# A change to a kernel

A Trainium2 kernel in Tile. Each change is traced through the code before it is run; then its result is given, and at the end why.

## The inputs

From the reference program:

~~~python
D_MODEL = 2048
BATCH = 1
SEQ = 1024
DEPTH = 1
DEC_BATCH = 8
DEC_SEQ = 8
PAST_LEN = 2048
PAGE_SIZE = 128
HEAD_DIM = 64
ROT_DIM = HEAD_DIM // 4
ROPE_THETA = 500000.0
BLK = 128
A_WINDOW = 128
A_Q_HEADS = 16
A_KV_HEADS = 2
A_GROUP = A_Q_HEADS // A_KV_HEADS
B_PAIRS = ((128, 1), (512, 4), (2048, 16))
B_Q_HEADS = 8
B_KV_HEADS = 4
B_GROUP = B_Q_HEADS // B_KV_HEADS
A_WIDTH = A_Q_HEADS * HEAD_DIM
B_WIDTH = B_Q_HEADS * HEAD_DIM
A_KV_WIDTH = A_KV_HEADS * HEAD_DIM
B_KV_WIDTH = B_KV_HEADS * HEAD_DIM
SIZES = ([A_WIDTH, A_KV_WIDTH, A_KV_WIDTH, A_WIDTH]
         + [B_WIDTH, B_KV_WIDTH, B_KV_WIDTH] * len(B_PAIRS)
         + [B_WIDTH, D_MODEL, D_MODEL])
IN_WIDTH = sum(SIZES)
SPLIT_POINTS = tuple(int(c) for c in np.cumsum(SIZES)[:-1])
SCALE = HEAD_DIM ** -0.5
DN_ALPHA = (2 * DEPTH) ** 0.25
DN_BETA = (8 * DEPTH) ** -0.25
LN_EPS = 1e-5
kernel_name = 'hybrid_gated_swa_dilated_step'
_drawn_inputs = setup_inputs
def setup_inputs(seed: int = 0) -> dict:
    key = jax.random.key(seed)
    ks = jax.random.split(key, 16)
    f32 = jnp.float32
    nrm = lambda k, shape: jax.random.normal(k, shape, f32)
    la = min(A_WINDOW, PAST_LEN)
    lb = [min(w, PAST_LEN) for w, _ in B_PAIRS]
    return {
        'x_prompt': nrm(ks[0], (BATCH, SEQ, D_MODEL)),
        'x_sample': nrm(ks[1], (DEC_BATCH, DEC_SEQ, D_MODEL)),
        'cache_a_kv': nrm(ks[2], (DEPTH, DEC_BATCH, la, 2, A_KV_HEADS, HEAD_DIM)),
        'cache_b0_kv': nrm(ks[3], (DEPTH, DEC_BATCH, lb[0], 2, B_KV_HEADS, HEAD_DIM)),
        'cache_b1_kv': nrm(ks[4], (DEPTH, DEC_BATCH, lb[1], 2, B_KV_HEADS, HEAD_DIM)),
        'cache_b2_kv': nrm(ks[5], (DEPTH, DEC_BATCH, lb[2], 2, B_KV_HEADS, HEAD_DIM)),
        'w_in': nrm(ks[6], (DEPTH, D_MODEL, IN_WIDTH)) * D_MODEL ** -0.5,
        'b_in': nrm(ks[7], (DEPTH, IN_WIDTH)) * 0.02,
        'sink_a': nrm(ks[8], (DEPTH, A_Q_HEADS)) * 0.5,
        'w_br_a': nrm(ks[9], (DEPTH, A_WIDTH, D_MODEL)) * (A_WIDTH ** -0.5 * DN_BETA),
        'w_br_b': nrm(ks[10], (DEPTH, B_WIDTH, D_MODEL)) * (B_WIDTH ** -0.5 * DN_BETA),
        'w_out': nrm(ks[11], (DEPTH, D_MODEL, D_MODEL)) * (D_MODEL ** -0.5 * DN_BETA),
        'ln_g': 1.0 + 0.02 * nrm(ks[12], (DEPTH, D_MODEL)),
        'ln_b': 0.02 * nrm(ks[13], (DEPTH, D_MODEL)),
    }
def setup_inputs(seed=0):
    import zlib
    import numpy as np
    out = dict(_drawn_inputs(seed))
    spreads = {}
    factors = {'b_in': 2.744,
     'sink_a': 8.0,
     'w_br_a': 3.591,
     'w_br_b': 4.508,
     'w_out': 2.808,
     'ln_g': 2.906,
     'ln_b': 2.776}
    for name, (base, spread) in spreads.items():
        noise = np.random.default_rng([zlib.crc32(name.encode()), seed]).standard_normal(out[name].shape)
        drawn = base * np.exp(spread * noise) if base else spread * noise
        out[name] = __import__('jax').numpy.asarray(drawn.astype(out[name].dtype))
    for name, factor in factors.items():
        out[name] = (out[name] * factor).astype(out[name].dtype)
    return out
~~~

## The kernel

This version passes the check below. Parts that the changes do not touch are left out, as marked.

~~~python
import math
from contextlib import ExitStack
import numpy as np
import concourse.bass as bass
import concourse.tile as tile
from concourse import mybir
from concourse._compat import with_exitstack
F32 = mybir.dt.float32
F32R = mybir.dt.float32r
U32 = mybir.dt.uint32
AF = mybir.ActivationFunctionType
ALU = mybir.AluOpType
AX = mybir.AxisListType
PSUM = bass.MemoryType.PSUM
RED = bass.bass_isa.ReduceOp
P = 128
DM = 2048
KT = DM // P
NT = 1024
NB = 8
NQ = 8
NS = NB * NQ
T = NT + NS
PAST = 2048
HD = 64
ROT = 16
THETA = 500000.0
DILS = (1, 4, 16)
WINS = (128, 512, 2048)
XA = 5
NV = 1536
CHUNKS = ((0, 384), (384, 768), (768, T))
ALPHA = 2.0 ** 0.25
EPS = 1e-5
NPAIR = 20
NKV = 14
BIG = -1.0e30
FT = (
    [("q", i, 1) for i in range(8)] + [("k", 0, 1), ("v", 0, 1)] + [("z", i, 1) for i in range(8)]
)
for _g, _d in enumerate(DILS):
    FT += [("q", 8 + 4 * _g + i, _d) for i in range(4)]
    FT += [("k", 1 + 2 * _g + i, _d) for i in range(2)]
    FT += [("v", 1 + 2 * _g + i, _d) for i in range(2)]
FT += [("z", 8 + i, 1) for i in range(4)] + [("g", i, 1) for i in range(32)]
ORDER = [9] + [n for n, f in enumerate(FT) if f[0] in "qkv" and n != 9]
ORDER += [n for k in "zg" for n, f in enumerate(FT) if f[0] == k]
class Weights:
    def __init__(self, nc, srcs):
        self.nc, self.srcs = nc, srcs
        self.loaded = self.split_n = 0
        self.raw, self.parts = {}, {}
    def use(self, pool, raws, parts):
        self.pool, self.raws, self.n, self.bufs = pool, raws, parts, parts
    def load_to(self, n):
        while self.loaded < min(n, len(self.srcs)):
            i = self.loaded
            raw = self.pool.tile([P, 1024], F32, tag="wraw", name="wraw", bufs=self.raws)
            src = self.srcs[i]
            if isinstance(src, tuple):
                for j in range(2):
                    self.nc.sync.dma_start(out=raw[:, 512 * j:512 * (j + 1)], in_=src[j])
            else:
                self.nc.sync.dma_start(out=raw, in_=src)
            self.raw[i] = raw
            self.loaded += 1
    def split_to(self, n):
        while self.split_n < min(n, 2 * len(self.srcs)):
            i = self.split_n
            self.load_to(i // 2 + 1)
            raw = self.raw[i // 2][:, (i % 2) * 512:(i % 2 + 1) * 512]
            hi = self.pool.tile([P, 512], F32R, tag="whi", name="whi", bufs=self.bufs)
            lo = self.pool.tile([P, 512], F32R, tag="wlo", name="wlo", bufs=self.bufs)
            self.nc.scalar.copy(hi, raw)
            self.nc.vector.tensor_tensor(out=lo, in0=raw, in1=hi.bitcast(F32), op=ALU.subtract)
            self.parts[i] = (hi, lo)
            self.split_n += 1
            if i % 2:
                del self.raw[i // 2]
    def get(self, i):
        self.split_to(i + 1)
        return self.parts.pop(i)
    def ahead(self, i):
        self.split_to(i + self.n - 1)
        self.load_to(self.split_n // 2 + self.raws - 1)
@with_exitstack
def layer_kernel(ctx: ExitStack, tc: tile.TileContext, A, O, S):
    nc = tc.nc
    const = ctx.enter_context(tc.tile_pool(name="const", bufs=1))
    ps = ctx.enter_context(tc.tile_pool(name="ps", bufs=4, space=PSUM))
    bias = const.tile([P, 78], F32, tag="bias", name="bias")
    ident = const.tile([P, P], F32, tag="ident", name="ident")
    masks = const.tile([P, 4, P], F32, tag="masks", name="masks")
    sink8 = const.tile([P, 16], F32, tag="sink8", name="sink8")
    sinkr = const.tile([P, 2], F32, tag="sinkr", name="sinkr")
    def psd():
        return ps.tile([P, 512], F32, tag="d", name="psd")
    def psa():
        return ps.tile([P, 512], F32, tag="a", name="psa")
    srcs = [tuple(A["w_in"][n, :, 512 * h:512 * (h + 1)] for n in ORDER[:2]) for h in range(4)]
    srcs += [A["w_in"][n, :, 1024 * h:1024 * (h + 1)] for n in ORDER[2:] for h in range(2)]
    for _ in CHUNKS:
        srcs += [A["w_br"][i] for i in range(24)]
        srcs += [A["w_out"][n, i] for n in range(4) for i in range(KT // 2)]
    W = Weights(nc, srcs)
    later, now = [], [0]
    def after(n, f):
        later.append((now[0] + n, f))
    def tick():
        now[0] += 1
        for x in [x for x in later if x[0] <= now[0]]:
            later.remove(x)
            x[1]()
    class Beside:
        def __init__(self, gen, rate):
            self.gen, self.rate, self.acc = gen, rate, 0.0
        def tick(self):
            tick()
            self.acc += self.rate
            while self.acc >= 1:
                self.acc -= 1
                r = next(self.gen, None)
                if r is not None:
                    self.rate = r
        def end(self):
            for _ in self.gen:
                pass
    xhi, xlo = [], []
    def in_proj(batches, g0, evac, tick):
        for fts in batches:
            def product(w, i, c, k):
                a, b = CHUNKS[c]
                h, l = (t[:, k % 4 * P:(k % 4 + 1) * P] for t in w)
                o = pts[i][c][:, :b - a]
                nc.tensor.matmul(o, lhsT=h, rhs=xhi[k][:, a:b], start=(k == 0), stop=False)
                nc.tensor.matmul(o, lhsT=h, rhs=xlo[k][:, a:b], start=False, stop=False)
                nc.tensor.matmul(o, lhsT=l, rhs=xhi[k][:, a:b], start=False, stop=(k == KT - 1))
            for kg in range(4):
                if kg == 0:
                    pts = [[psa() if i == 1 and c else psd() for c in range(3)] for i in range(len(fts))]
                if kg == 0 and g0 == 0:
                    ws = [W.get(i) for i in range(2)]
                    g0 = 2
                    for k in range(4):
                        for i in range(2):
                            for c in range(3):
                                product(ws[i], i, c, k)
                        tick()
                    continue
                for i, ft in enumerate(fts):
                    if g0 < 6:
                        next_x(2)
                        W.load_to(4)
                    W.ahead(g0)
                    if g0 == 5:
                        constants()
                    w = W.get(g0)
                    g0 += 1
                    for c, (a, b) in enumerate(CHUNKS):
                        for k in range(4 * kg, 4 * kg + 4):
                            product(w, i, c, k)
                        if kg == 3:
                            evac(ft, c, a, b, pts[i][c])
                        tick()
    ls, xa, xb = ExitStack(), ExitStack(), ExitStack()
    W.use(ls.enter_context(tc.tile_pool(name="w", bufs=1)), 2, 4)
    xpools = [xa.enter_context(tc.tile_pool(name="xa", bufs=1, reuse_waits="tile")),
              xb.enter_context(tc.tile_pool(name="xb", bufs=1, side="right"))]
    with tc.tile_pool(name="qp", bufs=2, side="right") as qp:
        cost = qp.tile([P, T], F32, tag="cost", name="cost", bufs=1)
        sint = qp.tile([P, T], F32, tag="sint", name="sint", bufs=1)
        todo, raws = list(range(KT)), {}
        def load_x():
            k = todo.pop(0)
            raws[k] = qp.tile([P, T], F32, tag="kv", name="xraw", bufs=3)
            nc.sync.dma_start(out=raws[k], in_=A["xT"][k])
        def split_x():
            k = len(xhi)
            raw = raws.pop(k)
            hi = xpools[k >= XA].tile([P, T], F32R, tag=f"xhi{k}", name=f"xhi{k}")
            lo = xpools[k >= XA].tile([P, T], F32R, tag=f"xlo{k}", name=f"xlo{k}")
            nc.scalar.copy(hi, raw)
            nc.vector.tensor_tensor(out=lo, in0=raw, in1=hi.bitcast(F32), op=ALU.subtract)
            xhi.append(hi)
            xlo.append(lo)
        def next_x(n=1):
            for _ in range(n):
                split_x()
                if todo:
                    load_x()
        def constants():
            nc.sync.dma_start(out=bias, in_=A["b_in"])
            for t, n in ((cost, "cost"), (sint, "sint"), (ident, "ident"), (masks, "masks")):
                nc.sync.dma_start(out=t, in_=A[n])
            nc.sync.dma_start(out=sink8, in_=A["sink"].partition_broadcast(P))
            nc.sync.dma_start(out=sinkr[:, 0:1], in_=A["sinkr"])
            after(6, lambda: nc.vector.tensor_scalar(out=sink8, in0=sink8, scalar1=8.0, scalar2=None, op0=ALU.mult))
            after(6, lambda: nc.vector.tensor_scalar(out=sinkr[:, 1:2], in0=sinkr[:, 0:1], scalar1=8.0, scalar2=None,
                                                     op0=ALU.mult))
        load_x()
        W.load_to(1)
        load_x()
        load_x()
        for k in range(8):
            next_x()
            W.split_to((1, 2, 2, 2, 3, 4, 4, 4)[k])
            W.load_to(1 + (k > 1) + (k > 5))
        SWAP = [i + 8 if i % 16 < 8 else i - 8 for i in range(32)]
        held = {}
        def cm(t, dil, a, b):
            if dil == 1:
                return t[:, a:b]
            return t[:, :NT].rearrange("p (c j) -> p j c", c=dil)[:, a // dil:b // dil, :]
        def nat(t, dil, n):
            return t[:, :n] if dil == 1 else t[:, :n].rearrange("p (j c) -> p j c", c=dil)
        def evac_qkv(ft, c, a, b, pt):
# ... lines 217 to 220 left out
            if kind == "v":
                if c == 0:
                    held["f"] = qp.tile([P, T], F32, tag="kv", name="kvf", bufs=3)
                f = held["f"]
                nc.scalar.activation(cm(f, dil, a, e), nat(pt, dil, m), AF.Identity, bias=bcol)
                if e < b:
                    nc.scalar.activation(f[:, NT:], pt[:, m:n], AF.Identity, bias=bcol)
                    after(2, lambda: store_kv(1, idx, dil, f))
                    for h in range(2):
                        after(2 + h, lambda h=h: split_v(idx, f, h))
                return
            raw = qp.tile([P, 384], F32, tag="raw", name="raw")
            sw = qp.tile([P, 384], F32, tag="sw", name="sw")
            nc.scalar.activation(raw[:, :n], pt[:, :n], AF.Identity, bias=bcol)
            nc.vector.stream_shuffle(sw[:, :n], raw[:, :n], SWAP)
            nc.vector.tensor_mul(raw[:, :n], raw[:, :n], cost[:, a:b])
            nc.vector.tensor_mul(sw[:, :n], sw[:, :n], sint[:, a:b])
            if c == 0:
                held["hi"] = qp.tile([P, NT], F32R, tag="hi", name="qhi", bufs=1)
                held["lo"] = qp.tile([P, NT], F32R, tag="lo", name="qlo", bufs=1)
                if kind == "k":
                    held["f"] = qp.tile([P, T], F32, tag="kv", name="kvf", bufs=3)
            hi, lo, f = held["hi"], held["lo"], held.get("f")
            if kind == "q":
                nc.vector.tensor_add(raw[:, :n], raw[:, :n], sw[:, :n])
# ... lines 246 to 251 left out
            def split():
                nc.scalar.copy(cm(hi, dil, a, e), src)
                nc.vector.tensor_tensor(out=cm(lo, dil, a, e), in0=src, in1=cm(hi, dil, a, e).bitcast(F32),
                                        op=ALU.subtract)
                if e < b:
                    after(3, store)
# ... lines 258 to 273 left out
        def store_kv(kv, idx, dil, f):
            g, i = (0, 0) if idx == 0 else (1 + (idx - 1) // 2, (idx - 1) % 2)
            w = min(NT, 128 if g == 0 else WINS[g - 1])
            j = NT // dil
            nc.gpsimd.dma_start(
                out=O[f"kv{g}"][kv, i].rearrange("p (c j) -> p c j", c=dil),
                in_=f[:, :NT].rearrange("p (c j) -> p c j", c=dil)[:, :, j - w // dil:])
            nc.gpsimd.dma_start(out=O[f"kvs{g}"][kv, i], in_=f[:, NT:])
        def split_v(idx, f, half):
            pt = psa()
            for j in range(4):
                blk = 4 * half + j
                nc.tensor.transpose(pt[:, j * P:(j + 1) * P], f[:, blk * P:(blk + 1) * P], ident)
            v = pt.rearrange("p (j h d) -> p j h d", j=4, h=2)
            vs = qp.tile([P, 4, 2, 2, HD], F32R, tag="kv", name="vs", bufs=3)
            nc.scalar.copy(vs[:, :, :, 0], v)
            nc.vector.tensor_tensor(out=vs[:, :, :, 1], in0=v, in1=vs[:, :, :, 0].bitcast(F32), op=ALU.subtract)
            def store():
                for h in range(2):
                    nc.gpsimd.dma_start(
                        out=S["vs"][2 * idx + h, :, 4 * half:4 * half + 4],
                        in_=vs[:, :, h].rearrange("p j s d -> p j (s d)").bitcast(F32))
            after(1, store)
            if half:
                return
            pt = psa()
            nc.tensor.transpose(pt[:NS, :P], f[:, NT:], ident)
            sv = qp.tile([NS, P], F32, tag="sv", name="sv")
            nc.scalar.copy(sv, pt[:NS, :P])
            nc.gpsimd.dma_start(out=S["sv"][idx], in_=sv)
        copies = []
        for g in range(4):
# ... lines 306 to 308 left out
            for b in range(NB):
                for r in range(0, n, step):
                    copies.append((g, b, r, min(n, r + step)))
        def tick_q():
            tick()
            if copies and now[0] > 30 and now[0] % 4 == 0:
                g, b, r, e = copies.pop(0)
                nc.gpsimd.dma_start(out=O[f"c{g}"][b, r:e], in_=A[f"c{g}"][b, NQ + r:NQ + e])
        in_proj([ORDER[:2]] + [[ft] for ft in ORDER[2:34]], 0, evac_qkv, tick_q)
        while later or copies:
            tick_q()
    def attention():
        units = attention_units()
        loads = {}
        pool = tc.tile_pool(name="ap", bufs=2, side="right", reuse_waits="tile")
        ap = pool.__enter__()
        def once(key, f):
            if key not in loads:
                loads[key] = f()
            return loads[key]
        def load_k(u):
            kv, lo, n = u["kv"], u["lo"], u["hi"] - u["lo"]
            k = ap.tile([P, 2, 384], F32R, tag="k12", name="k12")
            nc.sync.dma_start(out=k[:, :, :n].bitcast(F32),
                              in_=S["ks"][kv, :, :, lo:lo + n].rearrange("t p c -> p t c"))
            return k
        def load_v(u):
            v = ap.tile([P, 3, P], F32R, tag="vst", name="vst", bufs=3)
            lo, hi = u["lo"] // P, u["hi"] // P
            nc.sync.dma_start(out=v[:, :hi - lo].bitcast(F32), in_=S["vs"][u["kv"], :, lo:hi])
            return v
        def load_q(u):
            q = ap.tile([P, 2, 256], F32R, tag="qst", name="qst")
            c = 256 * (u["qb"] // 2)
            nc.sync.dma_start(out=q.bitcast(F32), in_=S["qs"][u["pair"], :, :, c:c + 256].rearrange("h p c -> p h c"))
            return q
        def at_load(u):
            u["k"] = once(("k", u["kv"], u["lo"], u["hi"]), lambda: load_k(u))
            u["q"] = once(("q", u["pair"], u["qb"] // 2), lambda: load_q(u))
        def at_scores(u):
            kbs = u["kbs"]
            n = len(kbs)
            u["v"] = once(("v", u["kv"], u["lo"], u["hi"]), lambda: load_v(u))
            sc = psa()
            q = u["q"][:, :, P * (u["qb"] % 2):P * (u["qb"] % 2 + 1)]
            for j, (kb, _) in enumerate(kbs):
                c = P * kb - u["lo"]
                for t in range(2):
                    nc.tensor.matmul(sc[:, 256 * j:256 * (j + 1)], lhsT=u["k"][:, t, c:c + P], rhs=q,
                                     start=(t == 0), stop=(t == 1))
            s = ap.tile([P, 3, 256], F32, tag="s", name="s", bufs=3)
            u["s"] = s
            sv = s.rearrange("p j (h q) -> p j h q", h=2)
            scv = sc.rearrange("p (j h q) -> p j h q", j=2, h=2)
            top = s[:, 2]
            if u["A"] and n == 2:
                nc.scalar.copy(top, sc[:, 256:512])
                nc.vector.copy_predicated(sv[:, 2], masks[:, 3:4].bitcast(U32).to_broadcast([P, 2, P]), scv[:, 0])
            elif n == 2:
                nc.vector.tensor_tensor(
                    out=sv[:, :2], in0=scv, in1=masks[:, 0:2].unsqueeze(2).to_broadcast([P, 2, 2, P]), op=ALU.add)
                nc.vector.tensor_max(top, s[:, 0], s[:, 1])
            else:
                mi = kbs[0][1]
                nc.vector.tensor_tensor(
                    out=sv[:, 1], in0=scv[:, 0], in1=masks[:, mi:mi + 1].to_broadcast([P, 2, P]), op=ALU.add)
                top = s[:, 1]
            u["md"] = ap.tile([P, 2, 256], F32, tag="md", name="md", bufs=3)
            nc.gpsimd.partition_all_reduce(u["md"][:, 0], top, P, RED.max)
# ... lines 378 to 390 left out
        def at_store(u):
            p, c = u["pair"], slice(P * u["qb"], P * (u["qb"] + 1))
            nc.sync.dma_start(out=S["md"][2 * p:2 * p + 2, :, c].rearrange("h i q -> i h q").unsqueeze(0),
                              in_=u["md"][0:1].rearrange("o i (h q) -> o i h q", h=2))
        def at_split(u):
            s, n = u["s"], len(u["kbs"])
            if u["A"] and n == 2:
                sv = s.rearrange("p j (h q) -> p j h q", h=2)
                nc.vector.tensor_mul(sv[:, 0], sv[:, 2], masks[:, 3:4].to_broadcast([P, 2, P]))
                nc.vector.tensor_sub(s[:, 1], s[:, 2], s[:, 0])
            w = slice(0, 2) if n == 2 else slice(1, 2)
            ph = ap.tile([P, 2, 256], F32R, tag="ph", name="ph")
            pl = ap.tile([P, 2, 256], F32R, tag="pl", name="pl")
            nc.scalar.copy(ph[:, w], s[:, w])
            nc.vector.tensor_sub(pl[:, w], s[:, w], ph[:, w].bitcast(F32))
            u["ph"], u["pl"] = ph, pl
        def at_values(u):
# ... lines 408 to 414 left out
            t = ap.tile([HD, 256], F32, tag="pvl", name="pvl", bufs=1)
            o = ap.tile([HD, 256], F32, tag="num", name="num")
# ... lines 417 to 445 left out
    def decode_a():
        with tc.tile_pool(name="da", bufs=1, side="right", reuse_waits="tile") as dp:
            kt = dp.tile([P, NB, P], F32, tag="kt", name="kt")
            v = dp.tile([P, NB, P], F32, tag="v", name="v")
            qst = dp.tile([P, 8, NS], F32, tag="qst", name="qst")
            qbd = dp.tile([P, NB, P], F32, tag="qbd", name="qbd")
            knew = dp.tile([P, NS], F32, tag="knew", name="knew")
            vnew = dp.tile([NQ, NB, P], F32, tag="vnew", name="vnew")
            mk = dp.tile([P, 136], F32, tag="mk", name="mk")
            s = dp.tile([P, NB, 136], F32, tag="s", name="s")
            pt = dp.tile([P, NB, P], F32, tag="pt", name="pt")
            ptn = dp.tile([NQ, NB, P], F32, tag="ptn", name="ptn")
            st = dp.tile([P, 4, NB], F32, tag="st", name="st")
            nc.sync.dma_start(out=kt, in_=A["kta"].rearrange("b p k -> p b k"))
            nc.sync.dma_start(out=v, in_=A["va"].rearrange("b p k -> p b k"))
            nc.sync.dma_start(out=mk, in_=A["mska"])
# ... lines 462 to 501 left out
            o = dp.tile([P, NB, P], F32, tag="kt", name="o")
            ot = dp.tile([P, 8, NS], F32, tag="qst", name="ot")
            for h in range(2):
                pa, pn = psa(), psa()
                for j in range(4):
                    b = 4 * h + j
# ... lines 508 to 540 left out
    qbd = None
    def queries_b():
        nonlocal qbd
        qbd = dq.tile([P, 3, NB, 2, 32], F32, tag="qbd", name="qbd")
        qst = dq.tile([P, 6, 2, NS], F32, tag="qst", name="qst")
# ... lines 546 to 559 left out
    def decode_b():
        with tc.tile_pool(name="db", bufs=1, side="right", reuse_waits="tile") as dp:
            knew = dp.tile([P, 3, 2, NS], F32, tag="knew", name="knew")
            mk = dp.tile([P, 672], F32, tag="mk", name="mk")
            nc.gpsimd.dma_start(out=mk, in_=A["mskb"])
            nc.gpsimd.dma_start(out=knew.rearrange("p g i t -> p (g i) t"), in_=S["sk"][1:7].rearrange("i p t -> p i t"))
            so = dp.tile([P, 2, 2, NS], F32, tag="so", name="so")
            COLS = [P] + 6 * [2 * P]
            todo = [(q, i) for q in range(NB // 2) for i in range(14)]
            tiles = {}
            def get(q, i):
                n = todo.index((q, i))
                for q_, i_ in todo[n:n + 3]:
                    if (q_, i_) not in tiles:
                        t = dp.tile([P, 2, 2, 256], F32, tag="kv", name="kv", bufs=3)
                        j, w = i_ % 7, COLS[i_ % 7]
                        for h in range(2):
                            if i_ < 7:
                                c = sum(COLS[:j])
                                nc.gpsimd.dma_start(out=t[:, h, :, :w], in_=A["ktb"][2 * q_ + h, :, :, c:c + w])
                            else:
                                nc.gpsimd.dma_start(out=t[:, h, :w // P], in_=A["vb"][2 * q_ + h, :, 2 * j - (j > 0):2 * j + 1])
                        tiles[q_, i_] = t
                return tiles[q, i]
# ... lines 584 to 586 left out
            for quad in range(NB // 2):
                bs = (2 * quad, 2 * quad + 1)
                s = dp.tile([P, 1688], F32, tag="s", name="s")
                st = dp.tile([P, 16], F32, tag="st", name="st", bufs=2)
                vnew = dp.tile([24, 2, 256], F32, tag="vnew", name="vnew", bufs=1)
# ... lines 592 to 632 left out
                ptn = dp.tile([24, P], F32, tag="ptn", name="ptn")
                ps_ = []
                def transposes(gi):
                    pa = psa()
                    p = dp.tile([P, 2, P], F32, tag="pt", name="pt", bufs=2)
                    w = COLS[gi] // P
                    for j in range(w):
                        c = starts[2 * gi - (gi > 0) + j]
                        nc.tensor.transpose(pa[:, P * j:P * (j + 1)], s[:, c:c + P], ident)
                    if gi == 0:
                        nc.tensor.transpose(pa[:24, P:2 * P], s[:, 128:152], ident)
                        nc.scalar.copy(ptn, pa[:24, P:2 * P])
                    nc.scalar.copy(p[:, :w], pa[:, :P * w].rearrange("p (b k) -> p b k", k=P))
                    ps_.append(p)
                transposes(0)
                yield
                for gi in range(7):
# ... lines 650 to 652 left out
                    ROWS = [(j, kp, 64 * j + 32 * kp) for j in range(2) for kp in range(2)]
# ... lines 654 to 666 left out
                o = dp.tile([P, P], F32, tag="o", name="o")
# ... lines 668 to 682 left out
    def weights_a():
        ma = dq.tile([P, P], F32, tag="ma", name="ma")
        da = dq.tile([P, P], F32, tag="da", name="da")
        for i, t in enumerate((ma, da)):
            nc.gpsimd.dma_start(out=t, in_=S["md"][:16, i].rearrange("h (b q) -> h b q", q=P))
        yield
        nc.scalar.activation(ma, ma, AF.Exp, bias=sinkr[:, 0:1], scale=-0.125)
        nc.vector.tensor_add(da, da, ma)
        nc.vector.reciprocal(out=da, in_=da)
        after(1, lambda: nc.sync.dma_start(out=S["wa"].rearrange("h (b q) -> (h b) q", q=P), in_=da))
    def weights_b(mp):
        m3, d3 = (mp.tile([32, 3, 256], F32, tag=x, name=x, bufs=1) for x in "md")
        top = mp.tile([32, 256], F32, tag="top", name="top", bufs=1)
        m, d = ([t[:, g] for g in range(3)] for t in (m3, d3))
        def by(t, g):
            return t.rearrange("h (c j) -> h j c", c=DILS[g])
        def na(t, g):
            return t.rearrange("h (j c) -> h j c", c=DILS[g])
# ... lines 701 to 712 left out
        for _ in range(4):
# ... lines 714 to 732 left out
    def merge():
        with tc.tile_pool(name="mp", bufs=1, side="right", reuse_waits="tile") as mp:
# ... lines 735 to 737 left out
            def load(i, g):
                num = mp.tile([P, T], F32, tag="num" if g else "o", name="num", bufs=1 if g else 2)
                w = mp.tile([P, NT], F32, tag="w", name="w", bufs=2)
                n = NT if g else T
                nc.sync.dma_start(out=num[:, :n], in_=S["num"][i + 4 * g, :, :n])
                src = S["wa"][2 * i:2 * i + 2] if i < 8 else S["wb"][g, 2 * (i - 8):2 * (i - 7)]
                for h in range(2):
                    nc.gpsimd.dma_start(out=w[HD * h:HD * (h + 1)], in_=src[h].partition_broadcast(HD))
                if g == 0:
                    zs[i] = mp.tile([P, T], F32, tag="z", name="z", bufs=2)
                    nc.gpsimd.dma_start(out=zs[i], in_=S["z"][i])
                got[i, g] = num, w
            def add(i, g):
                num, w = got[i, g]
                o = got[i, 0][0]
                if g == 0:
                    nc.vector.tensor_mul(o[:, :NT], o[:, :NT], w)
                    return
                nv = num[:, :NT].rearrange("p (c j) -> p j c", c=DILS[g])
                wv = w.rearrange("p (j c) -> p j c", c=DILS[g])
                nc.vector.tensor_mul(wv, nv, wv)
                nc.vector.tensor_add(o[:, :NT], o[:, :NT], w)
            def gate(i, half):
                c = slice(T // 2 * half, T // 2 * (half + 1))
                o, z = got[i, 0][0], zs[i]
                sg = mp.tile([P, T // 2], F32, tag="sg", name="sg")
                nc.scalar.activation(sg, z[:, c], AF.Sigmoid)
                nc.vector.tensor_mul(z[:, c], z[:, c], sg)
                nc.vector.tensor_mul(z[:, c], z[:, c], o[:, c])
# ... lines 767 to 791 left out
    def beside():
        nonlocal dq
        yield RATES[0]
        yield from attention()
        yield RATES[1]
        with tc.tile_pool(name="dq", bufs=1, side="right", reuse_waits="tile") as dq:
            qb, wa = queries_b(), weights_a()
            next(qb)
            next(wa)
            yield from decode_a()
            yield from qb
            yield from wa
            yield from decode_b()
        yield RATES[2]
        yield from merge()
    dq = None
    yt = {}
    def load_y(part, k):
        a, b = CHUNKS[part]
        yt[k] = ypool.tile([P, 2, 384], F32R, tag=f"y{k}", name=f"y{k}")
        nc.sync.dma_start(out=yt[k][:, 1, :b - a].bitcast(F32), in_=S["y"][k, :, a:b])
    def split_y(part, k):
        a, b = CHUNKS[part]
        hi, lo = yt[k][:, 0, :b - a], yt[k][:, 1, :b - a]
        nc.scalar.copy(hi, lo.bitcast(F32))
        nc.vector.tensor_tensor(out=lo, in0=lo.bitcast(F32), in1=hi.bitcast(F32), op=ALU.subtract)
    def load_g(ft, a, b):
        ga = gp.tile([P, 384], F32, tag="ga", name="ga")
        gb = gp.tile([P, 384], F32, tag="gb", name="gb")
        nc.sync.dma_start(out=ga[:, :b - a], in_=S["zg"][ft, :, a:b])
        nc.sync.dma_start(out=gb[:, :b - a], in_=S["zg"][16 + ft, :, a:b])
        return ga, gb
    ypool = gp = nxt = None
    rest = ORDER[34:]
    end = now[0] + 12 * len(rest)
    bg = Beside(beside(), 1.0)
    def tick_rest():
        nonlocal ypool, gp, nxt
        bg.tick()
        if now[0] == end - 6:
            bg.end()
            xa.close()
            ypool = ls.enter_context(tc.tile_pool(name="y", bufs=1, reuse_waits="tile"))
            gp = ls.enter_context(tc.tile_pool(name="gp", bufs=2, reuse_waits="tile"))
            for k in range(12):
                load_y(0, k)
                after(1 + k // 3, lambda k=k: split_y(0, k))
            nxt = load_g(0, *CHUNKS[0])
    with tc.tile_pool(name="zp", bufs=2, side="right") as zp:
        def evac_z(ft, c, a, b, pt):
            z = zp.tile([P, 384], F32, tag="z", name="z")
            nc.scalar.activation(z[:, :b - a], pt[:, :b - a], AF.Identity, bias=bias[:, ft:ft + 1])
            dst = S["z" if FT[ft][0] == "z" else "zg"][FT[ft][1], :, a:b]
            after(1, lambda: nc.sync.dma_start(out=dst, in_=z[:, :b - a]))
        in_proj([[ft] for ft in rest], 34 * 4, evac_z, tick_rest)
        while later:
            tick()
    xb.close()
    W.use(ctx.enter_context(tc.tile_pool(name="w2", bufs=1, side="right", reuse_waits="tile")), 3, 6)
    mpool = ctx.enter_context(tc.tile_pool(name="m", bufs=1, side="right", reuse_waits="tile"))
    hp = ctx.enter_context(tc.tile_pool(name="hp", bufs=1, side="right", reuse_waits="tile"))
    lng = hp.tile([P, DM], F32, tag="lng", name="lng")
    lnb = hp.tile([P, DM], F32, tag="lnb", name="lnb")
    after(20, lambda: nc.sync.dma_start(out=lng, in_=A["ln_g"].partition_broadcast(P)))
    after(25, lambda: nc.sync.dma_start(out=lnb, in_=A["ln_b"].partition_broadcast(P)))
    epst = hp.tile([P, 1], F32, tag="eps", name="eps")
    nc.vector.memset(epst, EPS)
    def norm_start(v):
        nc.vector.reciprocal(out=v[:, 2:3], in_=v[:, 2:3])
        nc.vector.scalar_tensor_tensor(out=v[:, 3:4], in0=v[:, 0:1], scalar=-1.0, in1=v[:, 2:3],
                                       op0=ALU.mult, op1=ALU.mult)
    def norm_pool(h, v, a, b):
        h = h[:, a:b]
        nc.scalar.activation(h, h, AF.Identity, bias=v[:, 3:4], scale=v[:, 2:3])
        nc.gpsimd.tensor_mul(h, h, lng[:h.shape[0], a:b])
        nc.gpsimd.tensor_add(h, h, lnb[:h.shape[0], a:b])
    def norm_scale(h, v, a, b):
        h = h[:, a:b]
        nc.vector.scalar_tensor_tensor(out=h, in0=h, scalar=v[:, 0:1], in1=lng[:h.shape[0], a:b],
                                       op0=ALU.subtract, op1=ALU.mult)
    def norm_shift(h, v, a, b):
        h = h[:, a:b]
        nc.vector.scalar_tensor_tensor(out=h, in0=h, scalar=v[:, 2:3], in1=lnb[:h.shape[0], a:b],
                                       op0=ALU.mult, op1=ALU.add)
    def norm_vector(h, v, a, b):
        norm_scale(h, v, a, b)
        norm_shift(h, v, a, b)
    gi = 78 * 4
    for part, (a, b) in enumerate(CHUNKS):
        last = part == len(CHUNKS) - 1
        n = b - a
        tiles = [(t, min(P, b - t)) for t in range(a, b, P)]
        m = mpool.tile([P, KT, 768], F32R, tag="m", name="m")
        for ft in range(KT):
# ... lines 886 to 914 left out
        for i, (t, c) in enumerate(tiles):
            h = hp.tile([P, DM], F32, tag=f"h{i}", name=f"h{i}")
# ... lines 917 to 922 left out
        if last:
# ... lines 924 to 926 left out
            W.use(ctx.enter_context(tc.tile_pool(name="w3", bufs=1, reuse_waits="tile")), 3, KT)
            W.n = 6
        stats = [hp.tile([P, 4, 6], F32, tag=f"stats{i}", name=f"stats{i}") for i in range(len(tiles))]
        mv = hp.tile([P, 16], F32, tag="mv", name="mv")
        m4 = mv.rearrange("p (i f) -> p i f", f=4)[:, :len(tiles)]
        nc.vector.memset(mv, 1.0)
        def out_proj(i, k, pt, whi, wlo):
            t, c = tiles[i]
            st, en = k == 0, k == KT - 1
            if c == P:
                h, l = (m[:, k, j + t - a:j + t - a + P] for j in (0, 384))
                nc.tensor.matmul(pt, lhsT=h, rhs=whi, start=st, stop=False)
                nc.tensor.matmul(pt, lhsT=l, rhs=whi, start=False, stop=False)
                nc.tensor.matmul(pt, lhsT=h, rhs=wlo, start=False, stop=en)
            else:
                hl = m[:, k, t - a:t - a + 2 * c]
                nc.tensor.matmul(pt, lhsT=hl, rhs=whi, start=st, stop=False)
                nc.tensor.matmul(pt, lhsT=hl, rhs=wlo, start=False, stop=en)
        def evac_out(i, nq, pt):
            c = tiles[i][1]
            hv = hs[i][:c, 512 * nq:512 * (nq + 1)]
            if c < P:
                lo = hp.tile([NS, 512], F32, tag="lo", name="lo")
                nc.scalar.copy(lo, pt[c:])
            nc.vector.scalar_tensor_tensor(out=hv, in0=hv, scalar=ALPHA, in1=pt[:c], op0=ALU.mult, op1=ALU.add)
            if c < P:
                nc.vector.tensor_add(hv, hv, lo)
            nc.vector.bn_stats(out=stats[i][:c, nq], in_=hv)
            if nq == 3:
                nc.vector.bn_aggr(out=mv[:c, 4 * i:4 * i + 2], in_=stats[i][:c])
# ... lines 957 to 1003 left out
RATES = (1.0, 1.15, 0.9)
def attention_units():
    units = []
    for kv in range(2):
# ... lines 1008 to 1013 left out
        for kv in range(4):
# ... lines 1015 to 1021 left out
def _inputs(inp):
    f = np.float32
    c_ = np.ascontiguousarray
    x = np.concatenate([inp["x_prompt"].reshape(NT, DM), inp["x_sample"].reshape(NS, DM)], 0)
    a = {"xn": x}
    a["xT"] = c_(x.T).reshape(KT, P, T)
    a["w_in"] = c_(inp["w_in"][0].reshape(KT, P, 78, P).transpose(2, 1, 0, 3)).reshape(78, P, DM)
    br = np.concatenate([inp["w_br_a"][0], inp["w_br_b"][0]], 0)
    br = br.reshape(3, 4, P, KT, P).transpose(3, 0, 2, 1, 4).reshape(24, 2, P, 512)
    a["w_br"] = c_(br.transpose(0, 2, 1, 3)).reshape(24, P, 1024)
    a["w_out"] = c_(inp["w_out"][0].reshape(8, 2, P, 4, 512).transpose(3, 0, 2, 1, 4)).reshape(4, 8, P, 1024)
    a["b_in"] = c_(inp["b_in"][0].reshape(78, P).T)
# ... lines 1034 to 1052 left out
    pos = np.concatenate([np.arange(NT), np.tile(PAST + np.arange(NQ), NB)]).astype(f)
    ang = (inv[:, None] * pos[None]).astype(f)
    c, s = np.cos(ang), np.sin(ang)
    cost, sint = np.ones((P, T), f), np.zeros((P, T), f)
# ... lines 1057 to 1075 left out
def kernel(**inputs):
# ... lines 1077 to 1079 left out
    inp = {k: np.asarray(v) for k, v in inputs.items()}
    arrays = _inputs(inp)
    nc = _bacc.Bacc("TRN2", target_bir_lowering=False, num_devices=1)
    A, O, S = {}, {}, {}
    for n, a in arrays.items():
        A[n] = nc.dram_tensor(n, a.shape, mybir.dt.from_np(a.dtype), kind="ExternalInput").ap()
    outs = {"y": (T, DM)}
    ws = (128,) + WINS
# ... lines 1088 to 1092 left out
    for n, s in outs.items():
        O[n] = nc.dram_tensor("o_" + n, s, F32, kind="ExternalOutput").ap()
# ... lines 1095 to 1097 left out
    for n, s in scr.items():
        S[n] = nc.dram_tensor("s_" + n, s, F32, kind="Internal").ap()
# ... lines 1100 to 1118 left out
~~~

## The check

Each version is built for the chip and then run in the instruction-level simulator with its race detector on. The run must end, and the outputs must be finite and agree with the reference within bounds. A version can fail by a data race, a semaphore race, a deadlock, NaN or inf, wrong values, a read of memory that it has not written, or a refusal by the build. The simulator fills memory that was never written with NaN and refuses most reads of bytes that still belong to an earlier tile. Tile gives a tile its slot at its first write; tiles of one tag take their slots in the order in which the code first writes them, while other ready work may be reordered; a deadlock over slots is found when the kernel is built.

## Change 1, to the kernel above

~~~diff
--- before.py
+++ after.py
@@ -30,6 +30,7 @@
 XA = 5
 NV = 1536
 CHUNKS = ((0, 384), (384, 768), (768, T))
+ICH = ((0, 480), (480, 960), (960, T))
 ALPHA = 2.0 ** 0.25
 EPS = 1e-5
 NPAIR = 20
@@ -43,8 +44,13 @@
     FT += [("k", 1 + 2 * _g + i, _d) for i in range(2)]
     FT += [("v", 1 + 2 * _g + i, _d) for i in range(2)]
 FT += [("z", 8 + i, 1) for i in range(4)] + [("g", i, 1) for i in range(32)]
-ORDER = [9] + [n for n, f in enumerate(FT) if f[0] in "qkv" and n != 9]
-ORDER += [n for k in "zg" for n, f in enumerate(FT) if f[0] == k]
+_Q, _K, _V = ([n for n, f in enumerate(FT) if f[0] == k] for k in "qkv")
+_KV = [n for kv in zip(_V, _K) for n in kv]
+PAIRS = [(n, _Q[i]) for i, n in enumerate(_KV)]
+PAIRS += [(_Q[i], _Q[i + 1]) for i in range(len(_KV), len(_Q), 2)]
+NQKV = len(PAIRS)
+_Z = [n for k in "zg" for n, f in enumerate(FT) if f[0] == k]
+PAIRS += [(_Z[i], _Z[i + 1]) for i in range(0, len(_Z), 2)]
 class Weights:
     def __init__(self, nc, srcs):
         self.nc, self.srcs = nc, srcs
@@ -90,15 +96,14 @@
     ps = ctx.enter_context(tc.tile_pool(name="ps", bufs=4, space=PSUM))
     bias = const.tile([P, 78], F32, tag="bias", name="bias")
     ident = const.tile([P, P], F32, tag="ident", name="ident")
-    masks = const.tile([P, 4, P], F32, tag="masks", name="masks")
     sink8 = const.tile([P, 16], F32, tag="sink8", name="sink8")
     sinkr = const.tile([P, 2], F32, tag="sinkr", name="sinkr")
     def psd():
         return ps.tile([P, 512], F32, tag="d", name="psd")
     def psa():
         return ps.tile([P, 512], F32, tag="a", name="psa")
-    srcs = [tuple(A["w_in"][n, :, 512 * h:512 * (h + 1)] for n in ORDER[:2]) for h in range(4)]
-    srcs += [A["w_in"][n, :, 1024 * h:1024 * (h + 1)] for n in ORDER[2:] for h in range(2)]
+    srcs = [tuple(A["w_in"][0, :, 512 * h:512 * (h + 1)] for h in range(2))]
+    srcs += [A["w_in"][n // 4, :, 1024 * (n % 4):1024 * (n % 4 + 1)] for n in range(1, 4 * len(PAIRS))]
     for _ in CHUNKS:
         srcs += [A["w_br"][i] for i in range(24)]
         srcs += [A["w_out"][n, i] for n in range(4) for i in range(KT // 2)]
@@ -126,42 +131,60 @@
             for _ in self.gen:
                 pass
     xhi, xlo = [], []
-    def in_proj(batches, g0, evac, tick):
-        for fts in batches:
-            def product(w, i, c, k):
-                a, b = CHUNKS[c]
-                h, l = (t[:, k % 4 * P:(k % 4 + 1) * P] for t in w)
-                o = pts[i][c][:, :b - a]
-                nc.tensor.matmul(o, lhsT=h, rhs=xhi[k][:, a:b], start=(k == 0), stop=False)
-                nc.tensor.matmul(o, lhsT=h, rhs=xlo[k][:, a:b], start=False, stop=False)
-                nc.tensor.matmul(o, lhsT=l, rhs=xhi[k][:, a:b], start=False, stop=(k == KT - 1))
-            for kg in range(4):
-                if kg == 0:
-                    pts = [[psa() if i == 1 and c else psd() for c in range(3)] for i in range(len(fts))]
-                if kg == 0 and g0 == 0:
-                    ws = [W.get(i) for i in range(2)]
-                    g0 = 2
-                    for k in range(4):
-                        for i in range(2):
-                            for c in range(3):
-                                product(ws[i], i, c, k)
-                        tick()
+    def in_proj(pairs, g0, evac, tick, temp):
+        for fts in pairs:
+            pts = [[psd() for _ in range(2)] for _ in range(2)]
+            acc = psa()
+            for kg in range(8):
+                if len(xhi) < KT:
+                    next_x(2)
+                if g0 == 6:
+                    constants()
+                W.ahead(g0)
+                hi, lo = W.get(g0)
+                g0 += 1
+                def moving(i, c, kk):
+                    k = 2 * kg + kk
+                    a, b = ICH[c]
+                    h, l = (t[:, (2 * kk + i) * P:(2 * kk + i + 1) * P] for t in (hi, lo))
+                    o = pts[i][c][:, :b - a]
+                    nc.tensor.matmul(o, lhsT=h, rhs=xhi[k][:, a:b], start=(k == 0), stop=False)
+                    nc.tensor.matmul(o, lhsT=h, rhs=xlo[k][:, a:b], start=False, stop=False)
+                    nc.tensor.matmul(o, lhsT=l, rhs=xhi[k][:, a:b], start=False, stop=(k == KT - 1))
+                    if k == KT - 1:
+                        evac(fts[i], c, a, b, pts[i][c])
+                def still(kk):
+                    k = 2 * kg + kk
+                    h, l = (t[:, 2 * kk * P:(2 * kk + 2) * P] for t in (hi, lo))
+                    xh, xl = (x[k][:, ICH[2][0]:] for x in (xhi, xlo))
+                    o = acc[:, :2 * P]
+                    nc.tensor.matmul(o, lhsT=xh, rhs=h, start=(k == 0), stop=False)
+                    nc.tensor.matmul(o, lhsT=xl, rhs=h, start=False, stop=False)
+                    nc.tensor.matmul(o, lhsT=xh, rhs=l, start=False, stop=(k == KT - 1))
+                if kg < 7:
+                    moving(0, 0, 0), moving(0, 0, 1), moving(0, 1, 0)
+                    tick()
+                    moving(0, 1, 1), moving(1, 0, 0), moving(1, 0, 1)
+                    tick()
+                    moving(1, 1, 0), moving(1, 1, 1), still(0), still(1)
+                    tick()
                     continue
-                for i, ft in enumerate(fts):
-                    if g0 < 6:
-                        next_x(2)
-                        W.load_to(4)
-                    W.ahead(g0)
-                    if g0 == 5:
-                        constants()
-                    w = W.get(g0)
-                    g0 += 1
-                    for c, (a, b) in enumerate(CHUNKS):
-                        for k in range(4 * kg, 4 * kg + 4):
-                            product(w, i, c, k)
-                        if kg == 3:
-                            evac(ft, c, a, b, pts[i][c])
-                        tick()
+                still(0), still(1)
+                t = temp()
+                nc.scalar.copy(t, acc[:, :2 * P])
+                moving(0, 0, 0), moving(0, 0, 1)
+                tick()
+                pt = psa()
+                for i in range(2):
+                    nc.tensor.transpose(pt[:, P * i:P * (i + 1)], t[:, P * i:P * (i + 1)], ident)
+                moving(0, 1, 0), moving(0, 1, 1)
+                evac(fts[0], 2, *ICH[2], pt[:, :P])
+                moving(1, 0, 0)
+                tick()
+                moving(1, 0, 1)
+                moving(1, 1, 0), moving(1, 1, 1)
+                evac(fts[1], 2, *ICH[2], pt[:, P:2 * P])
+                tick()
     ls, xa, xb = ExitStack(), ExitStack(), ExitStack()
     W.use(ls.enter_context(tc.tile_pool(name="w", bufs=1)), 2, 4)
     xpools = [xa.enter_context(tc.tile_pool(name="xa", bufs=1, reuse_waits="tile")),
@@ -190,7 +213,7 @@
                     load_x()
         def constants():
             nc.sync.dma_start(out=bias, in_=A["b_in"])
-            for t, n in ((cost, "cost"), (sint, "sint"), (ident, "ident"), (masks, "masks")):
+            for t, n in ((cost, "cost"), (sint, "sint"), (ident, "ident")):
                 nc.sync.dma_start(out=t, in_=A[n])
             nc.sync.dma_start(out=sink8, in_=A["sink"].partition_broadcast(P))
             nc.sync.dma_start(out=sinkr[:, 0:1], in_=A["sinkr"])
@@ -201,10 +224,10 @@
         W.load_to(1)
         load_x()
         load_x()
-        for k in range(8):
+        for k in range(4):
             next_x()
-            W.split_to((1, 2, 2, 2, 3, 4, 4, 4)[k])
-            W.load_to(1 + (k > 1) + (k > 5))
+            W.split_to((1, 1, 2, 2)[k])
+            W.load_to(1 + (k > 1))
         SWAP = [i + 8 if i % 16 < 8 else i - 8 for i in range(32)]
         held = {}
         def cm(t, dil, a, b):
@@ -229,15 +252,15 @@
                     for h in range(2):
                         after(2 + h, lambda h=h: split_v(idx, f, h))
                 return
-            raw = qp.tile([P, 384], F32, tag="raw", name="raw")
-            sw = qp.tile([P, 384], F32, tag="sw", name="sw")
+            raw = qp.tile([P, n if c == 2 else 480], F32, tag="raws" if c == 2 else "raw", name="raw")
+            sw = qp.tile([P, 480], F32, tag="sw", name="sw", bufs=1)
             nc.scalar.activation(raw[:, :n], pt[:, :n], AF.Identity, bias=bcol)
             nc.vector.stream_shuffle(sw[:, :n], raw[:, :n], SWAP)
             nc.vector.tensor_mul(raw[:, :n], raw[:, :n], cost[:, a:b])
             nc.vector.tensor_mul(sw[:, :n], sw[:, :n], sint[:, a:b])
             if c == 0:
-                held["hi"] = qp.tile([P, NT], F32R, tag="hi", name="qhi", bufs=1)
-                held["lo"] = qp.tile([P, NT], F32R, tag="lo", name="qlo", bufs=1)
+                held["hi"] = qp.tile([P, NT], F32R, tag="hi", name="qhi")
+                held["lo"] = qp.tile([P, NT], F32R, tag="lo", name="qlo")
                 if kind == "k":
                     held["f"] = qp.tile([P, T], F32, tag="kv", name="kvf", bufs=3)
             hi, lo, f = held["hi"], held["lo"], held.get("f")
@@ -298,7 +321,7 @@
                 return
             pt = psa()
             nc.tensor.transpose(pt[:NS, :P], f[:, NT:], ident)
-            sv = qp.tile([NS, P], F32, tag="sv", name="sv")
+            sv = qp.tile([NS, 2 * P], F32, tag="sv", name="sv", bufs=2)[:, :P]
             nc.scalar.copy(sv, pt[:NS, :P])
             nc.gpsimd.dma_start(out=S["sv"][idx], in_=sv)
         copies = []
@@ -314,7 +337,8 @@
             if copies and now[0] > 30 and now[0] % 4 == 0:
                 g, b, r, e = copies.pop(0)
                 nc.gpsimd.dma_start(out=O[f"c{g}"][b, r:e], in_=A[f"c{g}"][b, NQ + r:NQ + e])
-        in_proj([ORDER[:2]] + [[ft] for ft in ORDER[2:34]], 0, evac_qkv, tick_q)
+        in_proj(PAIRS[:NQKV], 0, evac_qkv, tick_q,
+                lambda: qp.tile([P, 2 * P], F32, tag="sv", name="still", bufs=2))
         while later or copies:
             tick_q()
     def attention():
@@ -322,6 +346,8 @@
         loads = {}
         pool = tc.tile_pool(name="ap", bufs=2, side="right", reuse_waits="tile")
         ap = pool.__enter__()
+        masks = ap.tile([P, 4, P], F32, tag="masks", name="masks", bufs=1)
+        nc.sync.dma_start(out=masks, in_=A["masks"])
         def once(key, f):
             if key not in loads:
                 loads[key] = f()
@@ -333,7 +359,7 @@
                               in_=S["ks"][kv, :, :, lo:lo + n].rearrange("t p c -> p t c"))
             return k
         def load_v(u):
-            v = ap.tile([P, 3, P], F32R, tag="vst", name="vst", bufs=3)
+            v = ap.tile([P, 3, P], F32R, tag="vst", name="vst")
             lo, hi = u["lo"] // P, u["hi"] // P
             nc.sync.dma_start(out=v[:, :hi - lo].bitcast(F32), in_=S["vs"][u["kv"], :, lo:hi])
             return v
@@ -348,7 +374,6 @@
         def at_scores(u):
             kbs = u["kbs"]
             n = len(kbs)
-            u["v"] = once(("v", u["kv"], u["lo"], u["hi"]), lambda: load_v(u))
             sc = psa()
             q = u["q"][:, :, P * (u["qb"] % 2):P * (u["qb"] % 2 + 1)]
             for j, (kb, _) in enumerate(kbs):
@@ -394,6 +419,7 @@
                               in_=u["md"][0:1].rearrange("o i (h q) -> o i h q", h=2))
         def at_split(u):
             s, n = u["s"], len(u["kbs"])
+            u["v"] = once(("v", u["kv"], u["lo"], u["hi"]), lambda: load_v(u))
             if u["A"] and n == 2:
                 sv = s.rearrange("p j (h q) -> p j h q", h=2)
                 nc.vector.tensor_mul(sv[:, 0], sv[:, 2], masks[:, 3:4].to_broadcast([P, 2, P]))
@@ -453,7 +479,6 @@
             vnew = dp.tile([NQ, NB, P], F32, tag="vnew", name="vnew")
             mk = dp.tile([P, 136], F32, tag="mk", name="mk")
             s = dp.tile([P, NB, 136], F32, tag="s", name="s")
-            pt = dp.tile([P, NB, P], F32, tag="pt", name="pt")
             ptn = dp.tile([NQ, NB, P], F32, tag="ptn", name="ptn")
             st = dp.tile([P, 4, NB], F32, tag="st", name="st")
             nc.sync.dma_start(out=kt, in_=A["kta"].rearrange("b p k -> p b k"))
@@ -500,6 +525,7 @@
             yield
             yield
             o = dp.tile([P, NB, P], F32, tag="kt", name="o")
+            pt = dp.tile([P, NB, P], F32, tag="qbd", name="pt")
             ot = dp.tile([P, 8, NS], F32, tag="qst", name="ot")
             for h in range(2):
                 pa, pn = psa(), psa()
@@ -822,8 +848,8 @@
         nc.sync.dma_start(out=gb[:, :b - a], in_=S["zg"][16 + ft, :, a:b])
         return ga, gb
     ypool = gp = nxt = None
-    rest = ORDER[34:]
-    end = now[0] + 12 * len(rest)
+    rest = PAIRS[NQKV:]
+    end = now[0] + 24 * len(rest)
     bg = Beside(beside(), 1.0)
     def tick_rest():
         nonlocal ypool, gp, nxt
@@ -839,11 +865,11 @@
             nxt = load_g(0, *CHUNKS[0])
     with tc.tile_pool(name="zp", bufs=2, side="right") as zp:
         def evac_z(ft, c, a, b, pt):
-            z = zp.tile([P, 384], F32, tag="z", name="z")
+            z = zp.tile([P, 480], F32, tag="z", name="z")
             nc.scalar.activation(z[:, :b - a], pt[:, :b - a], AF.Identity, bias=bias[:, ft:ft + 1])
             dst = S["z" if FT[ft][0] == "z" else "zg"][FT[ft][1], :, a:b]
             after(1, lambda: nc.sync.dma_start(out=dst, in_=z[:, :b - a]))
-        in_proj([[ft] for ft in rest], 34 * 4, evac_z, tick_rest)
+        in_proj(rest, 8 * NQKV, evac_z, tick_rest, lambda: zp.tile([P, 2 * P], F32, tag="still", name="still", bufs=1))
         while later:
             tick()
     xb.close()
@@ -1025,7 +1051,8 @@
     x = np.concatenate([inp["x_prompt"].reshape(NT, DM), inp["x_sample"].reshape(NS, DM)], 0)
     a = {"xn": x}
     a["xT"] = c_(x.T).reshape(KT, P, T)
-    a["w_in"] = c_(inp["w_in"][0].reshape(KT, P, 78, P).transpose(2, 1, 0, 3)).reshape(78, P, DM)
+    w = inp["w_in"][0].reshape(KT, P, 78, P)[:, :, np.array(PAIRS)]
+    a["w_in"] = c_(w.transpose(2, 1, 0, 3, 4)).reshape(39, P, 2 * DM)
     br = np.concatenate([inp["w_br_a"][0], inp["w_br_b"][0]], 0)
     br = br.reshape(3, 4, P, KT, P).transpose(3, 0, 2, 1, 4).reshape(24, 2, P, 512)
     a["w_br"] = c_(br.transpose(0, 2, 1, 3)).reshape(24, P, 1024)
~~~

### Trace

1. Hunks in order.
- `ICH` adds column chunks 480, 480, 128.
- `PAIRS` and `NQKV` replace `ORDER`.
- `masks` leaves the `const` pool.
- `srcs` indexes a new `w_in` layout.
- `in_proj` is rewritten: four `psd` banks, one `psa` accumulator `acc`, one `psa` transpose target, and a `temp` tile.
- `constants` drops masks, and the prologue makes 4 x splits instead of 8.
- `evac_qkv`: `raw` is 480 wide, with a new tag `raws`; `sw` has 1 buffer; `hi`/`lo` have 2.
- Tag `sv` grows to `2 * P` and also holds `still`.
- `masks` goes into `ap`; `vst` goes from 3 to 2 buffers; `load_v` moves to `at_split`.
- `decode_a`: `pt` takes tag `qbd`.
- `rest` and `end` are counted in pairs; `z` is 480 wide and `zp` gets `still`.
- `_inputs` reorders `w_in`.

2. Pair list. `FT` has q 0-7, k 8, v 9, z 10-17, three groups of 8 at 18-41, z 42-45, g 46-77. So `_Q` has 20, `_K` 7, `_V` 7, and `_KV` 14. There are 14 mixed pairs plus 3 q pairs, so `NQKV` = 17. `_Z` has 44, giving 22 pairs. The total is 39, and each of the 78 feature tiles appears once.

3. Weight layout. `w` has shape (16, P, 39, 2, P); after the transpose it is (39, P, 16, 2, P), so the column is 256k + 128i + c. `srcs` has 4 * 39 = 156 entries of 1024 columns, 312 halves of 512. Half kg of a pair holds k = 2kg, 2kg+1. `moving` slices `(2 * kk + i) * P`, which is k offset 256kk plus 128i: correct. The second call starts at 8 * 17 = 136 and ends at 312, and `gi = 78 * 4` is 312. The first src is a two-part tuple for columns 0-511 and 512-1023, which `load_to` handles.

4. Weight buffers. At g0 = 0, `ahead` splits to 3 and loads to 2. At g0 = 1 it splits to 4 and loads to 3, and raw 0 is already fully split. Parts 0-3 fill the four slots. At g0 = 2 the fifth part waits for part 0, whose matmuls are earlier in code. No cycle.

5. Are the x tiles present when read? The prologue splits k = 0..3. Then kg = 0 splits 4, 5, and so on until kg = 5 splits 14, 15. kg reads 2kg and 2kg+1, always split already. `load_x` runs three ahead, so `raws.pop(k)` finds its tile. In the later `in_proj`, `len(xhi)` is 16 and the closed `qp` is not touched.

6. Constants. `if g0 == 6` fires before `g0 += 1` at kg = 6 of the first pair. `bias`, `cost`, `sint` and `ident` are thus written before the kg = 7 evacuations and transposes. The pair sequence passes 6 only once.

7. PSUM. 480 fp32 take 1920 bytes, within a 2 KiB bank. Four `psd` groups sit in four banks. `acc[:, :256]` is a single group: the first matmul has `start` at k = 0, the last has `stop` at k = 15. The Trainium skill on PSUM says that one `first_mm` clears the bits of the whole bank on the quadrants written; no other open group shares these banks, so no sum is lost.

8. Meaning of `still`. lhsT is x columns 960:1088, which is 128 wide; rhs is 256 weight columns. The result is [token, 2 x feature]. The three products hi*hi, lo*hi and hi*lo match `moving`. `t` copies it, and two fp32 transposes give [feature, token]. `evac` gets `pt[:, :P]` and `pt[:, P:2*P]` with bounds 960 and 1088. All of `t` and all read columns of `pt` are written before. The two transposes accumulate nothing.

9. Chunk arithmetic in `evac_qkv`. Lines 217-220 are left out; the visible uses fit e = min(b, 1024), m = e - a, n = b - a. The last chunk has n = 128, m = 64. With dil 16, `cm` gives 0:30, 30:60, 60:64, and `nat` splits 480 and 64 evenly. Dil 4 gives 120, 240, 256. The full width is covered.

10. `held` state. In kg = 7 the evacuations come as f0c0, f0c1, f0c2, then f1c0, f1c1, f1c2. Does f1c0 overwrite `hi` before the f0 store is emitted? It makes a new tile, and the closure keeps the old object; two slots exist per pair. The stored tile is safe.

11. Does a third tile arrive before a release is emitted? In `zp`, f1c0, f1c1, f1c2 are evacuated with no tick between, while `z` has 2 buffers and the stores come by `after(1)`. The third activation needs f1c0's slot, released by a DMA later in code. That DMA depends only on f1c0's activation, so it is ready work and can go ahead of the waiting write; scheduling sees the whole program. There is no cycle. In `qp` the tag `raws` keeps c = 2 apart.

12. Tag `a` across the background. `acc` holds one of four slots for most of a pair while attention and decode take others. By data, its matmuls need x tiles and weights, and its release needs the copy to `t`, whose readers are transposes into another `a` tile. That target comes in code after `acc`'s last read, and can need a background tile's release. Bank counts in the omitted decode lines are not visible.

13. SBUF in the first phase, bytes per partition: const 312+512+64+8 (about 928 with padding), w 24576, x 16*2*4352 = 139264. qp: cost, sint and three kv 21760, raw 3840, raws 1024, sw 1920, hi and lo 16384, sv 2048, making 46976. The sum is 211744 against about 212,800. It fits by about 1,100, if the omitted lines 258-273 hold no large tile; they are not guessed at.

14. SBUF in attention: 164768 + zp (3840+1024) + ap visible (k12 6144, vst 3072, qst 4096, s 9216, md 6144, ph/pl 8192, pvl 1024, num 2048, masks 2048 = 41984) = 211616. The old visible sum is 211360, so growth is 256 bytes. Merge and decode_b shrink by 256 (2048 less const, 1792 more zp); decode_a shrinks further by the `pt` tile.

15. `masks` is now a local of `attention`, loaded before any unit's scores; the visible readers are nested there. `load_v` at `at_split` still precedes `at_values` by name. Two `vst` slots: a third load waits for value matmuls that need their own v, ph and pl. `k12` already runs on two slots with the same keys. The unit order is partly left out.

16. `pt` in `decode_a` follows the score phase, with the same 4096 bytes as `qbd`. Lines 462-501 are left out.

17. Tick counts. Each pair has 24 ticks, and 24 * 22 = 528 = 12 * 44. At `end - 6`, 18 ticks of the last pair are done, so kg 6 and 7 remain, reading k = 12..15. `xa` holds k < 5, so closing it is safe. y 36864 + gp 6144 = 43008, below xa's 43520. z is stored in the first 144 ticks, as before.

18. Weighing. No fault was found on any printed line. The riskiest new access is the `still` path with its transposed chunk, closed by `evac(fts[0], 2, *ICH[2], pt[:, :P])` matching the [feature, token] shape. The remaining risk is the margin of about 1,100 bytes and slot waits in omitted lines. The forecast is a pass.

Verdict before the run: it passes the check (chance of passing: 80 in 100).

### Result

The version passed the check. It also gave the right result on a Trainium2 chip.

## Why change 1 passed

A near version deadlocked:

~~~text
DeadlockException: Deadlock detected!
Tile wraw_670 (needed by I-671, InstDMACopy from kernel.py::70) is waiting for a slot of tag 'wraw' (without tag= or offset=, a tile's tag is its name) of pool 'w' (bufs=2); all of that tag's slots are held by wraw_451, wraw_599.
Tile raw_509 (needed by I-511, InstActivation from kernel.py::258) is waiting for a slot of tag 'raw' (without tag= or offset=, a tile's tag is its name) of pool 'qp' (bufs=2); all of that tag's slots are held by raw_487, raw_502.
Tile psa_543 (needed by I-584, InstMatmult from kernel.py::162) is waiting for a slot of tag 'a' of pool 'ps' (bufs=4); all of that tag's slots are held by psa_469, psa_520, psa_528, psa_557.
[cut]
~~~

From that version to this one:

~~~diff
--- before.py
+++ after.py
@@ -97,5 +97,4 @@
     bias = const.tile([P, 78], F32, tag="bias", name="bias")
     ident = const.tile([P, P], F32, tag="ident", name="ident")
-    masks = const.tile([P, 4, P], F32, tag="masks", name="masks")
     sink8 = const.tile([P, 16], F32, tag="sink8", name="sink8")
     sinkr = const.tile([P, 2], F32, tag="sinkr", name="sinkr")
@@ -215,5 +214,5 @@
         def constants():
             nc.sync.dma_start(out=bias, in_=A["b_in"])
-            for t, n in ((cost, "cost"), (sint, "sint"), (ident, "ident"), (masks, "masks")):
+            for t, n in ((cost, "cost"), (sint, "sint"), (ident, "ident")):
                 nc.sync.dma_start(out=t, in_=A[n])
             nc.sync.dma_start(out=sink8, in_=A["sink"].partition_broadcast(P))
@@ -254,5 +253,5 @@
                         after(2 + h, lambda h=h: split_v(idx, f, h))
                 return
-            raw = qp.tile([P, 480], F32, tag="raw", name="raw")
+            raw = qp.tile([P, n if c == 2 else 480], F32, tag="raws" if c == 2 else "raw", name="raw")
             sw = qp.tile([P, 480], F32, tag="sw", name="sw", bufs=1)
             nc.scalar.activation(raw[:, :n], pt[:, :n], AF.Identity, bias=bcol)
@@ -348,4 +347,6 @@
         pool = tc.tile_pool(name="ap", bufs=2, side="right", reuse_waits="tile")
         ap = pool.__enter__()
+        masks = ap.tile([P, 4, P], F32, tag="masks", name="masks", bufs=1)
+        nc.sync.dma_start(out=masks, in_=A["masks"])
         def once(key, f):
             if key not in loads:
~~~

The easiest place to break is the end of each pair in `in_proj`. `moving(1, 0, 1)` evacuates chunk 0 of the second feature tile, `moving(1, 1, 1)` evacuates chunk 1, and `evac(fts[1], 2, ...)` follows with no `tick()` between them. With a single two-slot `raw` tag, the third evacuation must wait for one of the first two.

In the near version, `raw_509`, needed by I-511, waited while `raw_487` and `raw_502` held both slots. `psa_543` waited on `psa_469`, `psa_520`, `psa_528` and `psa_557`. Likely `psa_469` is the transpose target that I-511 would read, the next three are `split_v` tiles, and `psa_543` is the next pair's `acc`. The message is cut and the lines that schedule `split` are left out, so the full cycle is not shown.

This version writes `tag="raws" if c == 2 else "raw"`. The activation of chunk 2 therefore never waits for a slot held by chunks 0 and 1, and its PSUM tile can drain; only the later shuffle still shares the single `sw` slot with them.

The extra tag costs 1024 bytes. By the visible sum with the limit of about 212,800, the first phase needs 211744. Had `masks` stayed in `const`, it would need 213792 (not run), so moving `masks` to `ap` makes room.

One rule this rests on, that a tile waits for a slot of its own tag, comes from the message and the checker's statement.

The trace in hindsight. The forecast was right. Step 11 came closest: it saw three evacuations without a tick and noted that `raws` "keeps c = 2 apart", but treated this as an aside. Its general argument, that a release later in code is ready work and can go ahead, is too weak: the near version deadlocked at that same place in `qp`. Step 12 weighed PSUM slots against background work and did not count `split_v` tiles. Step 18 named the `still` path as riskiest, not the slots. The pair counts, 211744, 211616, 43008 and the ticks recount correctly. Steps 9, 13, 15 and 16 leaned on left-out lines; the pass settles that the tiles fit and that the slot waits resolve at build.

To carry over. When a reordered loop evacuates three chunks of one tile without a tick between them, count the slots of each staging tag against the chunks held until deferred work, and follow which PSUM tile the waiting read keeps occupied.
